# A change to a kernel

A Trainium2 kernel in raw Bass. Each change is traced through the code before it is run; then its result is given, and at the end why.

## The inputs

From the reference program:

~~~python
D_MODEL = 1024
BATCH = 1
SEQ = 512
DEPTH = 2
N_MIXERS = 2
EPS = 1e-6
M_HEADS = 8
M_QK_DIM = D_MODEL // (2 * M_HEADS)
M_V_DIM = D_MODEL // M_HEADS
M_CHUNK = 64
GATE_CAP = 15.0
M_IN = 2 * M_HEADS * M_QK_DIM + M_HEADS * M_V_DIM + D_MODEL + 2 * M_HEADS
A_HEAD_DIM = 64
A_Q_HEADS = D_MODEL // A_HEAD_DIM
A_KV_HEADS = 2
A_GROUP = A_Q_HEADS // A_KV_HEADS
WINDOW = 128
A_BLOCK = 128
A_IN = (A_Q_HEADS + 2 * A_KV_HEADS) * A_HEAD_DIM
D_FF = int(math.ceil(8 * D_MODEL / 3 / 128)) * 128
CONV_W = 3
N_MLSTM_LAYERS = (DEPTH + 1) // 2
N_ATTN_LAYERS = DEPTH // 2
kernel_name = "hybrid_mlstm_swa_sink_convffn"
_drawn_inputs = setup_inputs
def setup_inputs(seed: int = 0) -> dict:
    key = jax.random.key(seed)
    ks = jax.random.split(key, 24)
    nrm = lambda k, shape, s: jax.random.normal(k, shape, jnp.float32) * s
    LM, LA = N_MLSTM_LAYERS, N_ATTN_LAYERS
    f_bias = jnp.broadcast_to(jnp.linspace(3.0, 6.0, M_HEADS), (LM, M_HEADS)) + nrm(ks[2], (LM, M_HEADS), 0.1)
    i_bias = nrm(ks[3], (LM, M_HEADS), 0.1)
    gain = lambda k: 1.0 + nrm(k, (DEPTH, D_MODEL), 0.02)
    return {
        "x": nrm(ks[0], (BATCH, SEQ, D_MODEL), 1.0),
        "m_w_in": nrm(ks[1], (LM, D_MODEL, M_IN), D_MODEL ** -0.5),
        "m_gate_bias": jnp.stack([i_bias, f_bias], axis=1),
        "m_head_norm": 1.0 + nrm(ks[4], (LM, M_HEADS * M_V_DIM), 0.02),
        "m_w_out": nrm(ks[5], (LM, M_HEADS * M_V_DIM, D_MODEL), (M_HEADS * M_V_DIM) ** -0.5),
        "a_w_in": nrm(ks[6], (LA, D_MODEL, A_IN), D_MODEL ** -0.5),
        "a_b_in": nrm(ks[7], (LA, A_IN), 0.02),
        "a_sinks": nrm(ks[8], (LA, A_Q_HEADS), 0.5),
        "a_w_out": nrm(ks[9], (LA, A_Q_HEADS * A_HEAD_DIM, D_MODEL), (A_Q_HEADS * A_HEAD_DIM) ** -0.5),
        "a_b_out": nrm(ks[10], (LA, D_MODEL), 0.02),
        "norm_mix_pre": gain(ks[11]),
        "norm_mix_post": gain(ks[12]),
        "norm_ffn_pre": gain(ks[13]),
        "norm_ffn_post": gain(ks[14]),
        "f_w_up": nrm(ks[15], (DEPTH, D_MODEL, 2 * D_FF), D_MODEL ** -0.5),
        "f_conv_w": nrm(ks[16], (DEPTH, CONV_W, D_FF), CONV_W ** -0.5),
        "f_conv_b": nrm(ks[17], (DEPTH, D_FF), 0.02),
        "f_w_down": nrm(ks[18], (DEPTH, D_FF, D_MODEL), D_FF ** -0.5),
    }
def setup_inputs(seed=0):
    import zlib
    import numpy as np
    out = dict(_drawn_inputs(seed))
    spreads = {}
    factors = {'m_head_norm': 2.68, 'a_sinks': 7.666, 'norm_ffn_post': 3.2, 'f_conv_b': 3.316}
    for name, (base, spread) in spreads.items():
        noise = np.random.default_rng([zlib.crc32(name.encode()), seed]).standard_normal(out[name].shape)
        drawn = base * np.exp(spread * noise) if base else spread * noise
        out[name] = __import__('jax').numpy.asarray(drawn.astype(out[name].dtype))
    for name, factor in factors.items():
        out[name] = (out[name] * factor).astype(out[name].dtype)
    return out
~~~

## The kernel

This version passes the check below. Parts that the changes do not touch are left out, as marked.

~~~python
from contextlib import ExitStack
import concourse.bass as bass
from concourse import mybir
F32 = mybir.dt.float32
F32R = mybir.dt.float32r
BF16 = mybir.dt.bfloat16
ALU = mybir.AluOpType
ACT = mybir.ActivationFunctionType
P = 128
EPS = 1e-6
GATE_CAP = 15.0
MASKED = -1.0e30
# ... lines 13 to 15 left out
def trunk(nc, x, m_w_in, m_gate_bias, m_head_norm, m_w_out, a_w_in, a_b_in, a_sinks, a_w_out,
          a_b_out, norm_mix_pre, norm_mix_post, norm_ffn_pre, norm_ffn_post, f_w_up, f_conv_w,
          f_conv_b, f_w_down, out):
    S, D = x.shape[1], x.shape[2]
    NB = S // P
    KT = D // P
    FF = f_w_down.shape[1]
    FT = FF // P
    MH = m_gate_bias.shape[2]
    DK, DV = D // (2 * MH), D // MH
    DH = 64
    QH = a_sinks.shape[1]
    KVH = (a_w_in.shape[2] // DH - QH) // 2
# ... lines 29 to 31 left out
    HG = MH // 2
    AG = 4
    ASTEPS = QH // AG
    assert NB == 4 and KT == 8 and FT == 22 and MH == 8 and DV == P and DK == 64 and KVH == 2
    QK_UNITS, V_UNITS, O_UNITS = 2 * MH * DK // P, MH * DV * D // (P * D), D // P
# ... lines 37 to 41 left out
    G_MOUT = G_O + O_UNITS
    G_UP = [G_MOUT + KT, 0]
    G_DOWN = [G_UP[0] + 2 * FT, 0]
    G_AIN = G_DOWN[0] + FT
    A_UNITS = (QH + 2 * KVH) * DH // P
    A_TILE = [0, 1, 2, 3, KT, KT + 1, 4, 5, 6, 7]
    G_AOUT = G_AIN + A_UNITS
    G_UP[1] = G_AOUT + KT
    G_DOWN[1] = G_UP[1] + 2 * FT
    SLOT = [7] + [n % 4 for n in range(QK_UNITS + V_UNITS + O_UNITS)]
# ... lines 52 to 65 left out
        return counted(max(users, default=-1))
    def counted(g):
        return g + 1 + CREDIT
    with ExitStack() as ctx:
        def sb(name, shape, dt=F32):
            return ctx.enter_context(nc.sbuf_tensor(name, shape, dt))
        def sem(name):
            return ctx.enter_context(nc.semaphore(name))
        ps = ctx.enter_context(nc.psum_tensor("ps", [P, 8, HALF], F32))
# ... lines 75 to 77 left out
        act_hi = sb("act_hi", [P, KT, S], F32R)
        act_lo = sb("act_lo", [P, KT, S], F32R)
# ... lines 80 to 82 left out
        arena = sb("arena", [P, 64 * 256 + 40])
        KB = 256
        ident = sb("ident", [P, P])
# ... lines 86 to 108 left out
        asm = sb("asm", [P, 2, 6, AG])
# ... lines 110 to 117 left out
        gated = arena[:, Q:Q + 4 * KB].rearrange("p (k t) -> p k t", k=KT)
        K = Q + 16 * KB
        kw = arena[:, K:K + 8 * KB].rearrange("p (c f) -> p c f", c=NB)
        E = K + 8 * KB
        ew = arena[:, E:E + 4 * KB].rearrange("p (b t q) -> p b t q", b=2, t=HG)
        I = E + 4 * KB
        vec_rows = arena[:, I:I + 3 * P].rearrange("p (r f) -> p r f", r=3)
        itmp = arena[:, I:I + HG * DV1].rearrange("p (t q) -> p t q", t=HG)
        C = arena[:, I + HG * DV1:I + 2 * HG * DV1].rearrange("p (t q) -> p t q", t=HG)
        q_t = arena[:, 0:16 * KB].rearrange("p (k t) -> p k t", k=KT)
        k_t = arena[:, 16 * KB:18 * KB]
        v_t = arena[:, 18 * KB:20 * KB]
# ... lines 130 to 136 stand in the diff
        tmp = arena[:, 48 * KB:52 * KB]
        zn = arena[:, 52 * KB:60 * KB].rearrange("p (b f) -> p b f", b=2)
        hid_pair = [[w[:, 2, j * HALF:(j + 1) * HALF] for w in (w_hi, w_lo)] for j in range(2)]
        raw_in = [sem(f"raw_in{i}") for i in range(4)]
        w_hi_done, w_lo_done, w_used = sem("w_hi_done"), sem("w_lo_done"), sem("w_used")
        x_in = [sem(f"x_in{i}") for i in range(NB)]
        gain_in = sem("gain_in")
        vec_in, const_in, bout_in = sem("vec_in"), sem("const_in"), sem("bout_in")
        vec_mm, vec_done = sem("vec_mm"), sem("vec_done")
        out_done = sem("out_done")
        pool_done = sem("pool_done")
        act_chain, dve_chain = sem("act_chain"), sem("dve_chain")
        y_done, rs_post, rs_pre = sem("y_done"), sem("rs_post"), sem("rs_pre")
        yb_done, h_done = sem("yb_done"), sem("h_done")
        zn_done, zt_done, z_hi, z_lo = sem("zn_done"), sem("zt_done"), sem("z_hi"), sem("z_lo")
        cv0, cv1, cv2 = (sem(n) for n in ("cv0", "cv1", "cv2"))
        silu_done, hid_done = sem("silu_done"), sem("hid_done")
        hid_hi, hid_lo = sem("hid_hi"), sem("hid_lo")
        pj_used = sem("pj_used")
        tr_mm, gt_done, dsel_done, dec_mm, kt_mm, kw_done = (
            sem(n) for n in ("tr_mm", "gt_done", "dsel_done", "dec_mm", "kt_mm", "kw_done"))
        v_mm, v_done = sem("v_mm"), sem("v_done")
        row_ready = sem("row_ready")
        row_act = sem("row_act")
        u_mm, e_raw, e_exp, st_mm, w_done, n_mm, num_done, c_done, sq_done = (
            sem(n) for n in ("u_mm", "e_raw", "e_exp", "st_mm", "w_done", "n_mm", "num_done",
                             "c_done", "sq_done"))
        o_tanh, o_done = sem("o_tanh"), sem("o_done")
# ... lines 165 to 173 stand in the diff
            return (w_used, counted(G_V + 4 * half + 3)) if b == NB - 1 else (v_mm, 3 * half + b + 1)
        def products(n):
            last = [G_MOUT + KT, G_DOWN[0] + FT, G_AOUT + KT, G_DOWN[1] + FT][n // NB] - 1
            return (w_used, counted(last)) if n % NB == NB - 1 else (y_done, n - n // NB + 1)
# ... lines 178 to 202 stand in the diff
        def heads(bank, place, pr=slice(None)):
            three = ps[pr, bank, 0:(HG - 1) * DV1].rearrange("p (t v) -> p t v", v=DV1)
            last = head(bank, place, HG - 1, pr).unsqueeze(1)
            return [(slice(0, HG - 1), three), (slice(HG - 1, HG), last)]
        def a_bank(n):
            return (0, 1, 2, 3, 2, 3, 5, 6, 7, 5)[n]
        def pair(s, j):
            return s // ASTEPS, s % ASTEPS * 2 + j // KVH, j % KVH
        OUT_SPLITS = {0: [0, 1], 1: [2], 2: [3], 3: [4], 4: [5], 5: [6], 6: [7]}
        LAST = TURNS[-2:]
# ... lines 213 to 217 left out
        def _(sp):
            def load(g, src, dst=None):
                s = SLOT[g] % 4
                dst = raw[:, s] if dst is None else dst
                nc.sync.dma_start(dst, src).then_inc(raw_in[s], 16)
            def load_free(g):
                last = [q for q in range(g) if SLOT[q] % 4 == SLOT[g] % 4]
                if last:
                    sp.wait_ge(w_lo_done, counted(last[-1]))
            def gains(post, pre):
                if post is not None:
                    nc.sync.dma_start(g_post[:], post.partition_broadcast(P)).then_inc(gain_in, 16)
                if pre is not None:
                    nc.sync.dma_start(g_pre[:], pre.partition_broadcast(P)).then_inc(gain_in, 16)
# ... lines 232 to 285 left out
            sp.wait_ge(zn_done, NB)
# ... lines 287 to 290 left out
            def ffn_loads(l):
# ... lines 292 to 298 left out
                with sp.Fori(1, FT // 2) as i:
                    for j in range(4):
                        sp.wait_ge(w_lo_done, i * 4 + counted(up + j - 4))
# ... lines 302 to 307 left out
                with sp.Fori(1, (FT - TAIL) // 2) as i:
                    for j in range(2):
                        sp.wait_ge(w_lo_done, i * 2 + counted(down + j - 2))
# ... lines 311 to 316 left out
            sp.wait_ge(zn_done, 2 * NB)
# ... lines 318 to 331 left out
            sp.wait_ge(zn_done, 3 * NB)
# ... lines 333 to 342 left out
            sp.wait_ge(zn_done, 4 * NB)
# ... lines 344 to 351 left out
        def _(pool):
            nc.gpsimd.memset(raw[:, 3], 0.0).then_inc(pool_done, 1)
            nc.gpsimd.memset(ident[:], 1.0).then_inc(pool_done, 1)
# ... lines 355 to 364 left out
                                    channel_multiplier=-1).then_inc(pool_done, 1)
            nc.gpsimd.affine_select(out=band[:, P:], in_=band[:, P:], compare_op=ALU.is_ge,
                                    fill=MASKED, base=0, pattern=[[-1, P]],
                                    channel_multiplier=1).then_inc(pool_done, 1)
            pool.wait_ge(vec_done, 1)
            nc.gpsimd.tensor_scalar(hn_half[:], head_norm, 0.5, None, ALU.mult).then_inc(pool_done, 1)
            pool.wait_ge(pool_done, 9)
            for n in range(O_UNITS):
# ... lines 373 to 378 stand in the diff
            def link(ins):
                chain[0] += 1
                ins.then_inc(act_chain, 1)
                act.wait_ge(act_chain, chain[0])
            def split_hi(g):
                s = SLOT[g]
                act.wait_ge(raw_in[s % 4], landed(g))
                act.wait_ge(w_used, freed(g))
                nc.scalar.copy(w_hi[:, s], raw[:, s % 4]).then_inc(w_hi_done, 1)
# ... lines 388 to 392 left out
            def norm_post(n, b, bank, biased=False):
                if biased:
                    act.wait_ge(yb_done, b + 1)
                    src = tmp
                else:
                    act.wait_ge(*products(n))
                    src = ps[:, bank:bank + 2].rearrange("p a f -> p (a f)")
                if n >= 2:
                    act.wait_ge(h_done, n - 1)
                link(nc.scalar.activation(zn[:, b % 2], src, ACT.Square,
                                          accum_out=stat[:, b % 2, 0:1]))
                rsqrt_mean(b, 0).then_inc(rs_post, 1)
            def norm_pre(n, b):
                if n < NB:
                    act.wait_ge(x_in[b], 16)
                    if n >= 2:
                        act.wait_ge(zn_done, n - 1)
                else:
                    act.wait_ge(h_done, n - NB + 1)
                link(nc.scalar.activation(tmp, h[:, b], ACT.Square, accum_out=stat[:, b % 2, 2:3]))
                rsqrt_mean(b, 2).then_inc(rs_pre, 1)
# ... lines 414 to 434 left out
            act.wait_ge(w_used, counted(G_GATE))
# ... lines 436 to 525 left out
            def ffn(l):
                up, down = G_UP[l], G_DOWN[l]
                def hi_pair(i, t):
                    for q in range(2):
                        g = up + 2 * t + q
                        s = (2 * t + q) % 4
                        act.wait_ge(raw_in[s], i * 16 + landed(g))
                        act.wait_ge(w_used, i * 4 + counted(g - 4))
                        nc.scalar.copy(w_hi[:, 4 + s], raw[:, s]).then_inc(w_hi_done, 1)
                def conv(i, t):
                    f = i * 2 + t
                    act.wait_ge(w_used, i * 4 + counted(up + 2 * t))
                    nc.scalar.activation(cv[:, t], ps[:, 2 * t], ACT.Identity,
                                         scale=taps[l][:, 2, bass.ds(f, 1)],
                                         bias=taps[l][:, 3, bass.ds(f, 1)]).then_inc(cv0, 1)
                    act.wait_ge(cv2, i * 2 + (l * FT + t + 1))
                    nc.scalar.activation(cv[:, t], cv[:, t], ACT.Silu).then_inc(silu_done, 1)
                nc.scalar.preload_act_table(ACT.Silu)
                if l == 0:
                    act.wait_ge(vec_done, 1)
                with act.Fori(0, FT // 2 - 1) as i:
                    conv(i, 0)
                    hi_pair(i, 2)
                    conv(i, 1)
                    hi_pair(i, 3)
                for j in range(2):
                    split_hi(down + j)
                for j in range(2):
                    nc.scalar.copy(hid_pair[j][0], hid[:, j]).then_inc(hid_hi, 1)
                conv(FT // 2 - 1, 0)
                conv(FT // 2 - 1, 1)
                nc.scalar.preload_act_table_set(LN_EXP_SET)
                with act.Fori(0, (FT - TAIL) // 2 - 1) as i:
                    for j in range(2):
                        act.wait_ge(raw_in[j], i * 16 + landed(down + 2 + j))
                        act.wait_ge(w_used, i * 2 + counted(down + j))
                        nc.scalar.copy(w_hi[:, j], raw[:, j]).then_inc(w_hi_done, 1)
                        nc.scalar.copy(hid_pair[j][0], hid[:, bass.ds(i * 2 + (2 + j), 1)]
                                       .rearrange("p a t -> p (a t)")).then_inc(hid_hi, 1)
                for n in range(FT - TAIL, FT):
                    split_hi(down + n)
                    if n == FT - 1:
                        act.wait_ge(hid_done, (l + 1) * FT + 2)
                    nc.scalar.copy(act_hi[:, n - (FT - TAIL)], hid[:, n]).then_inc(hid_hi, 1)
# ... lines 570 to 584 left out
            for n in range(4, A_UNITS):
                split_hi(G_AIN + n)
            def probs(s):
                b, blk = s % 2, s // ASTEPS
                lo = P if blk == 0 else 0
                act.wait_ge(mx_done, s + 1)
                for j in range(AG):
                    nc.scalar.activation(sc[:, b, j, lo:], sc[:, b, j, lo:], ACT.Exp,
                                         bias=asm[:, b, 1, j:j + 1], accum_out=asm[:, b, 2, j:j + 1])
                nc.scalar.activation(asm[:, b, 3], asm[:, b, 3], ACT.Exp).then_inc(p_done, 1)
            def turned(s):
                b, blk = s % 2, s // ASTEPS
                act.wait_ge(pt_mm, s + 1)
# ... lines 598 to 603 stand in the diff
                act.wait_ge(t_mm, n + 1)
                nc.scalar.copy(act_hi[:, 4 * half:4 * half + 4, b * P:(b + 1) * P],
                               ps[:, turn_bank(n)].rearrange("p (k t) -> p k t", t=P)).then_inc(t_hi, 1)
            turns_hi = [0]
            def work(w):
                if w[0] == "y":
                    norm_post(2 * NB + w[1], w[1], 6, biased=True)
# ... lines 611 to 645 stand in the diff
        def _(dve):
            chain = [0]
            def link(ins):
                chain[0] += 1
                ins.then_inc(dve_chain, 1)
                dve.wait_ge(dve_chain, chain[0])
            def split_lo(g):
                s = SLOT[g]
                dve.wait_ge(w_hi_done, g + 1)
                nc.vector.tensor_tensor(w_lo[:, s], raw[:, s % 4], w_hi[:, s].bitcast(F32),
                                        ALU.subtract).then_inc(w_lo_done, 1)
            gains_in = [0]
            def norm_post(n, b, bank, biased=False):
                y = tmp if biased else ps[:, bank:bank + 2].rearrange("p a f -> p (a f)")
                if n > 3 * NB:
                    dve.wait_ge(h_done, n)
                dve.wait_ge(rs_post, n + 1)
                if n == 4 * NB - 1:
                    for half in range(2):
                        hs = slice(half * HALF, (half + 1) * HALF)
                        link(nc.vector.scalar_tensor_tensor(tmp[:, hs], y[:, hs], stat[:, b % 2, 1:2],
                                                            g_post[:, hs], ALU.mult, ALU.mult))
                        nc.vector.tensor_tensor(h[:, b, hs], h[:, b, hs], tmp[:, hs], ALU.add)\
                            .then_inc(h_done, 1)
                    return
                link(nc.vector.scalar_tensor_tensor(tmp, y, stat[:, b % 2, 1:2], g_post[:], ALU.mult, ALU.mult))
                nc.vector.tensor_tensor(h[:, b], h[:, b], tmp, ALU.add).then_inc(h_done, 1)
            def add_bias(b):
                dve.wait_ge(*products(2 * NB + b))
                if b == 0:
                    dve.wait_ge(bout_in, 16)
                nc.vector.tensor_tensor(tmp, ps[:, 6:8].rearrange("p a f -> p (a f)"), b_out, ALU.add)\
                    .then_inc(yb_done, 1)
            def norm_pre(n, b):
                dve.wait_ge(rs_pre, n + 1)
                if n >= 2 and n < NB:
                    dve.wait_ge(zt_done, n - 1)
                nc.vector.scalar_tensor_tensor(zn[:, b % 2], h[:, b], stat[:, b % 2, 3:4], g_pre[:],
                                               ALU.mult, ALU.mult).then_inc(zn_done, 1)
            def norm_lo(n, b, bank):
                dve.wait_ge(z_hi, n + 1)
                nc.vector.tensor_tensor(act_lo[:, :, b * P:(b + 1) * P],
                                        ps[:, bank:bank + 2].rearrange("p a (k t) -> p (a k) t", t=P),
                                        act_hi[:, :, b * P:(b + 1) * P].bitcast(F32),
                                        ALU.subtract).then_inc(z_lo, 1)
# ... lines 691 to 695 left out
            nc.vector.memset(v_tok[:, :, :, DV:DV1], 1.0).then_inc(w_lo_done, CREDIT)
# ... lines 697 to 713 left out
            nc.vector.tensor_scalar(gate_b[32:32 + MH, 1:2], gate_b[32:32 + MH, 0:1], 1.0 / GATE_CAP, None,
                                    ALU.mult).then_inc(row_ready, 1)
            def copy_qk(n):
                dve.wait_ge(w_used, counted(G_QK + n))
                nc.vector.tensor_copy(qk_t[:, n], ps[:, 1 + n % 2]).then_inc(pj_used, 1)
# ... lines 719 to 920 left out
            def ffn(l):
# ... lines 922 to 928 left out
                def conv(i, t):
# ... lines 930 to 936 left out
                    nc.vector.scalar_tensor_tensor(cv[:, t, 2:], ps[:, 2 * t, 0:S - 2],
                                                   taps[l][:, 0, bass.ds(f, 1)], cv[:, t, 2:],
                                                   ALU.mult, ALU.add).then_inc(cv2, 1)
                    dve.wait_ge(silu_done, i * 2 + n)
                    dve.wait_ge(w_used, i * 4 + counted(up + 2 * t + 1))
                    nc.vector.tensor_tensor(hid[:, bass.ds(f, 1)].rearrange("p a t -> p (a t)"),
                                            ps[:, 2 * t + 1], cv[:, t], ALU.mult).then_inc(hid_done, 1)
# ... lines 944 to 948 left out
                def lo_hid(n):
                    dve.wait_ge(hid_hi, l * FT + n + 1)
                    j = n - (FT - TAIL)
                    hi, lo = (act_hi[:, j], act_lo[:, j]) if j >= 0 else hid_pair[n]
                    nc.vector.tensor_tensor(lo, hid[:, n], hi.bitcast(F32),
                                            ALU.subtract).then_inc(hid_lo, 1)
# ... lines 955 to 960 left out
                with dve.Fori(0, (FT - TAIL) // 2 - 1) as i:
                    for j in range(2):
                        dve.wait_ge(w_hi_done, i * 2 + (down + 2 + j + 1))
                        nc.vector.tensor_tensor(w_lo[:, j], raw[:, j], w_hi[:, j].bitcast(F32),
                                                ALU.subtract).then_inc(w_lo_done, 1)
                        dve.wait_ge(hid_hi, i * 2 + (l * FT + 2 + j + 1))
                        nc.vector.tensor_tensor(hid_pair[j][1], hid[:, bass.ds(i * 2 + (2 + j), 1)]
                                                .rearrange("p a t -> p (a t)"),
                                                hid_pair[j][0].bitcast(F32),
                                                ALU.subtract).then_inc(hid_lo, 1)
# ... lines 971 to 989 left out
            def add_a_bias(n, part=0, lo=0, hi=S):
                if n >= 6 and part == 0:
                    dve.wait_ge(qb_mm, n - 5)
                else:
                    dve.wait_ge(w_used, counted(G_AIN + n))
                t = A_TILE[n]
                dst = [*[q_t[:, m] for m in range(KT)], k_t, v_t][t]
                nc.vector.tensor_scalar(dst[:, lo:hi], ps[:, a_bank(n), lo:hi],
                                        a_bias[:, t:t + 1], None, ALU.add).then_inc(pj_used, 1)
# ... lines 999 to 1007 left out
            def masked_max(s):
                b, blk = s % 2, s // ASTEPS
                lo = P if blk == 0 else 0
                dve.wait_ge(s_mm, s + 1)
                if s >= 2:
                    dve.wait_ge(pt_mm, s - 1)
                for j in range(AG):
                    _, t, g = pair(s, j)
                    h0 = t + KT * g
                    ins = nc.vector.tensor_tensor_reduce(
                        out=sc[:, b, j, lo:],
                        in0=ps[:, g, (t % 2) * 2 * P + lo:(t % 2 + 1) * 2 * P],
                        in1=band[:, lo:], scale=DH ** -0.5, scalar=sink[:, h0:h0 + 1],
                        op0=ALU.add, op1=ALU.max, accum_out=asm[:, b, 0, j:j + 1])
                link(ins)
                nc.vector.tensor_tensor(by_pair(asm[:, b, 3]), sink_cols(s), by_pair(asm[:, b, 0]),
                                        ALU.subtract)
                nc.vector.tensor_scalar(asm[:, b, 1], asm[:, b, 0], -1.0, None, ALU.mult)\
                    .then_inc(mx_done, 1)
            def inverse(s):
                b = s % 2
# ... lines 1029 to 1044 stand in the diff
                dve.wait_ge(t_hi, n + 1)
                at = (slice(None), slice(4 * half, 4 * half + 4), slice(b * P, (b + 1) * P))
                nc.vector.tensor_tensor(act_lo[at], ps[:, turn_bank(n)].rearrange("p (k t) -> p k t", t=P),
                                        act_hi[at].bitcast(F32), ALU.subtract).then_inc(t_lo, 1)
            turns_lo = [0]
            split_lo(G_AIN + 7)
            masked_max(0)
            for n in range(6, A_UNITS):
                if n < 8:
                    split_lo(G_AIN + n + 2)
# ... lines 1055 to 1067 stand in the diff
                    add_a_bias(6 + s, 1, S // 2, S)
# ... lines 1069 to 1090 stand in the diff
        def _(pe):
            def three(dst, pairs):
                n = len(pairs)
                for i, (lh, ll, rh, rl) in enumerate(pairs):
                    nc.tensor.matmul(dst, lh, rh, start=(i == 0), stop=False)
                    nc.tensor.matmul(dst, lh, rl, start=False, stop=False)
                    last = nc.tensor.matmul(dst, ll, rh, start=False, stop=(i == n - 1))
                return last
            def project(slot, bank, lo=0, hi=S):
                uh, ul = unit(slot)
                return three(ps[:, bank, lo:hi],
                             [(uh[:, k], ul[:, k], act_hi[:, k, lo:hi], act_lo[:, k, lo:hi])
                              for k in range(KT)])
            def turn_norm(n, b, bank):
                pe.wait_ge(zn_done, n + 1)
# ... lines 1106 to 1112 left out
            def gate_or_qk(g, lo, hi):
                pe.wait_ge(z_lo, hi // P)
                pe.wait_ge(w_lo_done, counted(g))
                n = g - G_QK
                if n >= 2:
                    pe.wait_ge(pj_used, n - 1)
# ... lines 1119 to 1127 left out
            for n in range(1, QK_UNITS):
                gate_or_qk(G_QK + n, 0, S)
                if n == 4:
                    pe.wait_ge(vec_in, 16 * (6 + KVH))
# ... lines 1132 to 1135 left out
            def v_unit(n):
                g, half, kp = G_V + n, n // 4, n % 4
                s = SLOT[g]
                pe.wait_ge(w_lo_done, counted(g))
# ... lines 1140 to 1166 left out
            for n in range(2, V_UNITS):
                c = n - 2
                if c < NB:
                    if c >= 2:
                        pe.wait_ge(kw_done, c - 1)
                    else:
                        pe.wait_ge(pj_used, QK_UNITS)
# ... lines 1174 to 1244 left out
            def out_part(c, bank, g0, ks, last):
                cs = slice(c * P, (c + 1) * P)
                for k in ks:
                    s = SLOT[g0 + k]
                    for half in range(2):
                        hs = slice(half * HALF, (half + 1) * HALF)
                        dst = ps[:, bank + half]
                        nc.tensor.matmul(dst, act_hi[:, k, cs], w_hi[:, s, hs], start=(k == 0), stop=False)
                        nc.tensor.matmul(dst, act_hi[:, k, cs], w_lo[:, s, hs], start=False, stop=False)
                        ins = nc.tensor.matmul(dst, act_lo[:, k, cs], w_hi[:, s, hs], start=False,
                                               stop=(k == KT - 1))
                    if last:
                        ins.then_inc(w_used, 1)
                if not last and k == KT - 1:
                    ins.then_inc(y_done, 1)
# ... lines 1260 to 1277 left out
            def ffn(l, blocks_done, turn_last):
                up, down = G_UP[l], G_DOWN[l]
                blocks_done(NB // 2)
                for n in range(4):
                    pe.wait_ge(w_lo_done, counted(up + n))
# ... lines 1283 to 1288 left out
                with pe.Fori(1, FT // 2) as i:
                    for t in range(2):
                        pe.wait_ge(hid_done, i * 2 + (l * FT + t + 1))
                        pe.wait_ge(w_lo_done, i * 4 + counted(up + 2 * t))
                        project(4 + 2 * t, 2 * t).then_inc(w_used, 1)
                        pe.wait_ge(w_lo_done, i * 4 + counted(up + 2 * t + 1))
                        project(5 + 2 * t, 2 * t + 1).then_inc(w_used, 1)
                def down_part(s, pair, b, half, start, stop):
# ... lines 1297 to 1299 left out
                    hi, lo = pair
# ... lines 1301 to 1303 left out
                for j in range(2):
                    pe.wait_ge(w_lo_done, counted(down + j))
# ... lines 1306 to 1312 left out
                with pe.Fori(0, (FT - TAIL) // 2 - 1) as i:
                    for j in range(2):
                        pe.wait_ge(w_lo_done, i * 2 + counted(down + 2 + j))
# ... lines 1316 to 1320 left out
                for b in range(NB):
                    for s in range(TAIL):
                        if b == 0:
                            n = FT - TAIL + s
                            pe.wait_ge(w_lo_done, counted(down + n))
# ... lines 1326 to 1338 left out
            for n, lo, hi in [(n, 0, S // 2) for n in range(4)] + [(n, S // 2, S) for n in range(4)] \
# ... lines 1340 to 1342 left out
                pe.wait_ge(w_lo_done, counted(g))
                if n >= 4:
                    pe.wait_ge(pj_used, QK_UNITS + n - 1)
# ... lines 1346 to 1351 left out
            def turn_values():
                pe.wait_ge(pj_used, QK_UNITS + 6)
# ... lines 1354 to 1356 left out
                ins.then_inc(va_mm, 1)
            def scores(s):
                blk = s // ASTEPS
                if s >= 1:
                    pe.wait_ge(mx_done, s)
                pe.wait_ge(pj_used, QK_UNITS + (5 if s < 2 else A_UNITS if s < 6 else A_UNITS + 4))
                lo = P if blk == 0 else 0
                for j in range(AG):
                    _, t, g = pair(s, j)
                    pr = slice(g * DH, (g + 1) * DH)
                    dst = ps[:, g, (t % 2) * 2 * P + lo:(t % 2 + 1) * 2 * P]
                    ins = nc.tensor.matmul(dst, q_t[pr, t, blk * P:(blk + 1) * P],
                                           k_t[pr, (blk - 1) * P + lo:(blk + 1) * P], start=True, stop=True)
# ... lines 1370 to 1376 stand in the diff
                    for kb in range(1 if blk == 0 else 0, 2):
                        ins = nc.tensor.transpose(ps[:, 2 + j // 2, ((j % 2) * 2 + kb) * P:
                                                     ((j % 2) * 2 + kb + 1) * P],
                                                  sc[:, b, j, kb * P:(kb + 1) * P], ident[:])
                ins.then_inc(pt_mm, 1)
# ... lines 1382 to 1413 stand in the diff
                if n == 9:
# ... lines 1415 to 1453 stand in the diff
def kernel(**inputs):
    import numpy as np
    import concourse.bacc as bacc
    from concourse.bass_utils import run_bass_kernel_spmd
    nc = bacc.Bacc("TRN2", target_bir_lowering=False, num_devices=1)
    arrays, args = {}, []
    for name in _INS:
        a = np.ascontiguousarray(inputs[name])
# ... lines 1462 to 1469 left out
~~~

## The check

Each version is built for the chip and then run in the instruction-level simulator with its race detector on. The run must end, and the outputs must be finite and agree with the reference within bounds. A version can fail by a data race, a semaphore race, a deadlock, NaN or inf, wrong values, a read of memory that it has not written, or a refusal by the build. The simulator fills memory that was never written with NaN and refuses most reads of bytes that still belong to an earlier tile.

## Change 1, to the kernel above

~~~diff
--- before.py
+++ after.py
@@ -130,7 +130,6 @@
         va = arena[:, 20 * KB:22 * KB].rearrange("p (c f) -> p c f", c=NB)
         sc = arena[:, 22 * KB:30 * KB].rearrange("p (b j k) -> p b j k", b=2, j=AG)
         p_t = arena[:, 30 * KB:38 * KB].rearrange("p (b j k) -> p b j k", b=2, j=AG)
-        o_tok = arena[:, 38 * KB:46 * KB].rearrange("p (b f) -> p b f", b=2)
         b_out = arena[:, 60 * KB:64 * KB]
         hid = arena[:, 0:44 * KB].rearrange("p (f t) -> p f t", f=FT)
         cv = arena[:, 44 * KB:48 * KB].rearrange("p (b t) -> p b t", b=2)
@@ -165,9 +164,10 @@
         fac_dve, fac_act = sem("fac_dve"), sem("fac_act")
         hs_done, ht_mm, gated_done, op_hi, op_lo = (
             sem(n) for n in ("hs_done", "ht_mm", "gated_done", "op_hi", "op_lo"))
-        va_mm, va_done, s_mm, mx_done, p_done, pt_mm, pt_done, pv_mm, o_tok_done = (
+        va_mm, va_done, s_mm, mx_done, p_done, pt_mm, pt_done, pv_mm, o_hi, o_lo = (
             sem(n) for n in ("va_mm", "va_done", "s_mm", "mx_done", "p_done", "pt_mm", "pt_done",
-                             "pv_mm", "o_tok_done"))
+                             "pv_mm", "o_hi", "o_lo"))
+        pn_done = sem("pn_done")
         qb_mm = sem("qb_mm")
         t_mm, t_hi, t_lo, inv_done = sem("t_mm"), sem("t_hi"), sem("t_lo"), sem("inv_done")
         def values(half, b):
@@ -178,25 +178,21 @@
         def block_work(s):
             c, i = s // ASTEPS, s % ASTEPS
             if c < NB:
-                return {0: [("out", c - 2, 3), ("y", c - 2), ("turn", "out", c - 1, 0)],
-                        1: [("out", c - 1, 0), ("post", c - 2), ("turn", "out", c - 1, 1)],
-                        2: [("out", c - 1, 1), ("pre", c - 2), ("turn", "norm", c - 2, 0)],
-                        3: [("out", c - 1, 2), ("turn", "norm", c - 2, 1)]}[i]
-            if i == 0:
-                return [("out", NB - 2, 3), ("y", NB - 2), ("turn", "out", NB - 1, 0),
-                        ("turn", "out", NB - 1, 1)]
-            return [("out", NB - 1, 0), ("out", NB - 1, 1), ("post", NB - 2), ("out", NB - 1, 2),
-                    ("pre", NB - 2), ("turn", "norm", NB - 2, 0), ("turn", "norm", NB - 2, 1),
-                    ("out", NB - 1, 3), ("y", NB - 1), ("post", NB - 1), ("pre", NB - 1),
-                    ("turn", "norm", NB - 1, 0), ("turn", "norm", NB - 1, 1)]
+                return {0: [("y", c - 2), ("out", c - 1, 0), ("turn", c - 3, 1)],
+                        1: [("out", c - 1, 1), ("post", c - 2)],
+                        2: [("out", c - 1, 2), ("pre", c - 2)],
+                        3: [("out", c - 1, 3), ("turn", c - 2, 0)]}[i]
+            return [("y", NB - 2), ("out", NB - 1, 0), ("mix", AT_STEPS - 1), ("turn", NB - 3, 1),
+                    ("post", NB - 2), ("out", NB - 1, 1), ("pre", NB - 2), ("out", NB - 1, 2),
+                    ("turn", NB - 2, 0), ("turn", NB - 2, 1), ("out", NB - 1, 3), ("y", NB - 1),
+                    ("post", NB - 1), ("pre", NB - 1), ("turn", NB - 1, 0), ("turn", NB - 1, 1)]
         AT_STEPS = NB * ASTEPS
-        WORK = [[w for w in block_work(s) if w[2 if w[0] == "turn" else 1] >= 0]
-                for s in range(AT_STEPS + 2)]
+        WORK = [[w for w in block_work(s) if w[1] >= 0] for s in range(AT_STEPS + 1)]
         TURNS = [w for ws in WORK for w in ws if w[0] == "turn"]
-        def turn_of(what, b, half):
-            return TURNS.index(("turn", what, b, half))
         def turn_bank(n):
-            return 5 if n < len(TURNS) - 6 else n - (len(TURNS) - 6)
+            return 5 - (n % 2 if n >= len(TURNS) - 4 else 0)
+        def mixed(s):
+            return ps[:, 4, s % 2 * 2 * P:(s % 2 + 1) * 2 * P]
         def head(bank, place, t, pr=slice(None)):
             bank, t = (bank, t) if t < HG - 1 else (5, place)
             return ps[pr, bank, t * DV1:(t + 1) * DV1]
@@ -373,6 +369,12 @@
                 pool.wait_ge(o_tanh, n + 1)
                 nc.gpsimd.tensor_scalar(o_sig[:, n], o_sig[:, n], hn_half[:, n:n + 1], hn_half[:, n:n + 1],
                                         ALU.mult, ALU.add).then_inc(o_done, 1)
+            for s in range(AT_STEPS):
+                b, lo = s % 2, P if s < ASTEPS else 0
+                pool.wait_ge(inv_done, s + 1)
+                nc.gpsimd.tensor_tensor(sc[:, b, :, lo:], sc[:, b, :, lo:],
+                                        asm[:, b, 5].unsqueeze(2).to_broadcast([P, AG, 2 * P - lo]),
+                                        ALU.mult).then_inc(pn_done, 1)
         @block.scalar
         def _(act):
             chain = [0]
@@ -598,6 +600,11 @@
                 lo = P if blk == 0 else 0
                 nc.scalar.copy(p_t[:, b, :, lo:], ps[:, 2:4].rearrange("p a (j k) -> p (a j) k", k=2 * P)
                                [:, :, lo:]).then_inc(pt_done, 1)
+            def mixed_hi(s):
+                blk, n = s // ASTEPS, s % ASTEPS
+                act.wait_ge(pv_mm, s + 1)
+                nc.scalar.copy(act_hi[:, 2 * n:2 * n + 2, blk * P:(blk + 1) * P],
+                               mixed(s).rearrange("p (t q) -> p t q", t=2)).then_inc(o_hi, 1)
             def turn_hi(b, half):
                 n = turns_hi[0]
                 turns_hi[0] += 1
@@ -611,35 +618,35 @@
                 elif w[0] == "post":
                     norm_pre(3 * NB + w[1], w[1])
                 elif w[0] == "turn":
-                    turn_hi(w[2], w[3])
+                    turn_hi(w[1], w[2])
+                elif w[0] == "mix":
+                    mixed_hi(w[1])
             probs(0)
-            for s in range(AT_STEPS + 2):
-                if 1 <= s <= AT_STEPS and s != ASTEPS + 1:
+            for s in range(AT_STEPS):
+                if s >= 1:
                     turned(s - 1)
-                if s >= AT_STEPS:
-                    for w in sorted(WORK[s], key=lambda w: s == AT_STEPS and w[0] == "y"):
-                        work(w)
-                        if w == ("post", NB - 2):
-                            split_hi(G_UP[1])
-                            split_hi(G_UP[1] + 1)
-                        if w == ("turn", "norm", NB - 2, 1):
-                            split_hi(G_UP[1] + 2)
-                        if w == ("post", NB - 1):
-                            split_hi(G_UP[1] + 3)
-                    continue
-                if s >= 1:
                     for w in WORK[s - 1]:
                         if w[0] in ("y", "post"):
                             work(w)
                 for k in OUT_SPLITS.get(s, []):
                     split_hi(G_AOUT + k)
-                if s == ASTEPS:
-                    turned(s)
+                if s >= 1:
+                    mixed_hi(s - 1)
                 if s + 1 < AT_STEPS:
                     probs(s + 1)
                 for w in WORK[s]:
                     if w[0] == "turn":
                         work(w)
+            turned(AT_STEPS - 1)
+            for w in WORK[AT_STEPS]:
+                work(w)
+                if w == ("post", NB - 2):
+                    split_hi(G_UP[1])
+                    split_hi(G_UP[1] + 1)
+                if w == ("turn", NB - 2, 1):
+                    split_hi(G_UP[1] + 2)
+                if w == ("post", NB - 1):
+                    split_hi(G_UP[1] + 3)
             ffn(1)
             ffn_norms(1)
         @block.vector
@@ -1029,16 +1036,12 @@
                 dve.wait_ge(p_done, s + 1)
                 link(nc.vector.tensor_tensor(asm[:, b, 4], asm[:, b, 2], asm[:, b, 3], ALU.add))
                 nc.vector.reciprocal(asm[:, b, 5], asm[:, b, 4]).then_inc(inv_done, 1)
-            def normalised(s):
-                b, blk, n = s % 2, s // ASTEPS, s % ASTEPS
-                dve.wait_ge(pv_mm, s + 1)
-                dve.wait_ge(inv_done, s + 1)
-                if n == 0 and blk >= 2:
-                    dve.wait_ge(t_mm, turn_of("out", blk - 2, 1) + 1)
-                o = o_tok[:, blk % 2].rearrange("p (h d) -> p h d", d=DH)[:, n * AG:(n + 1) * AG]
-                nc.vector.tensor_tensor(
-                    o, ps[:, 4, 0:AG * DH].rearrange("p (j d) -> p j d", j=AG),
-                    asm[:, b, 5].unsqueeze(2).to_broadcast([P, AG, DH]), ALU.mult).then_inc(o_tok_done, 1)
+            def mixed_lo(s):
+                blk, n = s // ASTEPS, s % ASTEPS
+                dve.wait_ge(o_hi, s + 1)
+                at = (slice(None), slice(2 * n, 2 * n + 2), slice(blk * P, (blk + 1) * P))
+                nc.vector.tensor_tensor(act_lo[at], mixed(s).rearrange("p (t q) -> p t q", t=2),
+                                        act_hi[at].bitcast(F32), ALU.subtract).then_inc(o_lo, 1)
             def turn_lo(b, half):
                 n = turns_lo[0]
                 turns_lo[0] += 1
@@ -1055,13 +1058,26 @@
                 add_a_bias(n, 0, 0, S // 2)
             dve.wait_ge(va_mm, 1)
             nc.vector.tensor_copy(va[:].rearrange("p c f -> p (c f)"), ps[:, 4]).then_inc(va_done, 1)
-            for s in range(AT_STEPS + 2):
-                if s < AT_STEPS:
-                    inverse(s)
+            def work(w):
+                if w[0] == "turn":
+                    turn_lo(w[1], w[2])
+                elif w[0] == "mix":
+                    mixed_lo(w[1])
+                elif w[0] == "y":
+                    add_bias(w[1])
+                elif w[0] == "post":
+                    norm_post(2 * NB + w[1], w[1], 6, biased=True)
+                elif w[0] == "pre":
+                    norm_pre(3 * NB + w[1], w[1])
+            for s in range(AT_STEPS):
+                inverse(s)
+                for w in WORK[s]:
+                    if w[0] == "y":
+                        work(w)
                 if s + 1 < AT_STEPS:
                     masked_max(s + 1)
-                if 1 <= s <= AT_STEPS:
-                    normalised(s - 1)
+                if s >= 1:
+                    mixed_lo(s - 1)
                 for k in OUT_SPLITS.get(s, []):
                     split_lo(G_AOUT + k)
                 if s < 4:
@@ -1069,22 +1085,18 @@
                 if s == 1:
                     gains(2)
                 for w in WORK[s]:
-                    if w == ("pre", NB - 2):
-                        split_lo(G_UP[1])
-                    if w == ("turn", "norm", NB - 2, 0):
-                        split_lo(G_UP[1] + 1)
-                    if w == ("post", NB - 1):
-                        split_lo(G_UP[1] + 2)
-                    if w[0] == "turn":
-                        turn_lo(w[2], w[3])
-                    elif w[0] == "y":
-                        add_bias(w[1])
-                    elif w[0] == "post":
-                        norm_post(2 * NB + w[1], w[1], 6, biased=True)
-                    elif w[0] == "pre":
-                        norm_pre(3 * NB + w[1], w[1])
-                    if w == ("pre", NB - 1):
-                        split_lo(G_UP[1] + 3)
+                    if w[0] != "y":
+                        work(w)
+            for w in WORK[AT_STEPS]:
+                if w == ("pre", NB - 2):
+                    split_lo(G_UP[1])
+                if w == ("turn", NB - 2, 0):
+                    split_lo(G_UP[1] + 1)
+                if w == ("post", NB - 1):
+                    split_lo(G_UP[1] + 2)
+                work(w)
+                if w == ("pre", NB - 1):
+                    split_lo(G_UP[1] + 3)
             ffn(1)
             ffn_norms(1)
         @block.tensor
@@ -1370,7 +1382,7 @@
                 ins.then_inc(s_mm, 1)
             def turn_probs(s):
                 b, blk = s % 2, s // ASTEPS
-                pe.wait_ge(p_done, s + 1)
+                pe.wait_ge(pn_done, s + 1)
                 if s >= 1:
                     pe.wait_ge(pt_done, s)
                 for j in range(AG):
@@ -1382,32 +1394,41 @@
             def mix(s):
                 b, blk = s % 2, s // ASTEPS
                 pe.wait_ge(pt_done, s + 1)
-                if s >= 1:
-                    pe.wait_ge(o_tok_done, s)
+                if s >= 2:
+                    pe.wait_ge(o_lo, s - 1)
                 else:
                     pe.wait_ge(va_done, 1)
-                for j in range(AG):
-                    g = pair(s, j)[2]
-                    for kb in range(1 if blk == 0 else 0, 2):
-                        ins = nc.tensor.matmul(ps[:, 4, j * DH:(j + 1) * DH],
-                                               p_t[:, b, j, kb * P:(kb + 1) * P],
-                                               va[:, blk - 1 + kb, g * DH:(g + 1) * DH],
+                probs_of = p_t[:, b].rearrange("p (t g) k -> p g t k", g=KVH)
+                for kb in range(1 if blk == 0 else 0, 2):
+                    for g in range(KVH):
+                        gs = slice(g * DH, (g + 1) * DH)
+                        ins = nc.tensor.matmul(mixed(s)[gs], va[:, blk - 1 + kb, gs],
+                                               probs_of[:, g, :, kb * P:(kb + 1) * P],
                                                start=(kb == 0 or blk == 0), stop=(kb == 1))
                 ins.then_inc(pv_mm, 1)
-            def turn(what, b, half):
-                n = turn_of(what, b, half)
-                if what == "out":
-                    pe.wait_ge(o_tok_done, (b + 1) * ASTEPS)
-                else:
-                    pe.wait_ge(zn_done, 3 * NB + b + 1)
+            def turn(b, half):
+                n = TURNS.index(("turn", b, half))
+                pe.wait_ge(zn_done, 3 * NB + b + 1)
                 free = [q for q in range(n) if turn_bank(q) == turn_bank(n)]
                 if free:
                     pe.wait_ge(t_lo, free[-1] + 1)
-                src = o_tok[:, b % 2] if what == "out" else zn[:, b % 2]
+                if turn_bank(n) == 4:
+                    pe.wait_ge(o_lo, AT_STEPS)
                 for k in range(4):
                     ins = nc.tensor.transpose(ps[:, turn_bank(n), k * P:(k + 1) * P],
-                                              src[:, (4 * half + k) * P:(4 * half + k + 1) * P], ident[:])
+                                              zn[:, b % 2, (4 * half + k) * P:(4 * half + k + 1) * P],
+                                              ident[:])
                 ins.then_inc(t_mm, 1)
+            def out(b, q):
+                pe.wait_ge(o_lo, b * ASTEPS + q + 1)
+                if b == 0:
+                    pe.wait_ge(w_lo_done, counted(G_AOUT + 2 * q + 1))
+                if q == 0:
+                    if b == 0:
+                        pe.wait_ge(pj_used, QK_UNITS + A_UNITS + 4)
+                    else:
+                        pe.wait_ge(yb_done, b)
+                out_part(b, 6, G_AOUT, range(2 * q, 2 * q + 2), b == NB - 1)
             scores(0)
             for n in range(6, A_UNITS):
                 pe.wait_ge(w_lo_done, counted(G_AIN + n))
@@ -1415,39 +1436,33 @@
                     pe.wait_ge(pj_used, QK_UNITS + 7)
                 project(SLOT[G_AIN + n], a_bank(n), 0, S // 2).then_inc(qb_mm, 1)
             turn_values()
-            for s in range(AT_STEPS + 2):
-                if s + 1 < AT_STEPS:
+            def work(w):
+                if w[0] == "turn":
+                    turn(w[1], w[2])
+                elif w[0] == "out":
+                    out(w[1], w[2])
+                elif w[0] == "mix":
+                    mix(w[1])
+            for s in range(AT_STEPS):
+                last = s + 1 == AT_STEPS
+                if not last:
                     scores(s + 1)
-                mix_first = s < AT_STEPS - 1
-                if 1 <= s and mix_first:
+                    if s >= 1:
+                        mix(s - 1)
+                for w in WORK[s]:
+                    work(w)
+                if last:
                     mix(s - 1)
-                if s == ASTEPS:
-                    turn_probs(s)
-                for w in WORK[s]:
-                    if w[0] == "turn" and w not in LAST:
-                        turn(*w[1:])
-                    if w[0] == "out":
-                        b, q = w[1], w[2]
-                        pe.wait_ge(t_lo, turn_of("out", b, q // 2) + 1)
-                        if b == 0:
-                            pe.wait_ge(w_lo_done, counted(G_AOUT + 2 * q + 1))
-                        if q == 0:
-                            if b == 0:
-                                pe.wait_ge(pj_used, QK_UNITS + A_UNITS + 4)
-                            else:
-                                pe.wait_ge(yb_done, b)
-                        for k in range(2 * q, 2 * q + 2):
-                            out_part(b, 6, G_AOUT, [k], b == NB - 1)
-                            if k == 2 * q + (s < AT_STEPS) and s <= AT_STEPS and not mix_first:
-                                mix(s - 1)
                 if s < 4:
                     pe.wait_ge(pj_used, QK_UNITS + A_UNITS + s // 3)
                     project(SLOT[G_AIN + 6 + s], a_bank(6 + s), S // 2, S).then_inc(w_used, 1)
-                if s < AT_STEPS and s != ASTEPS:
-                    turn_probs(s)
+                turn_probs(s)
+            for w in WORK[AT_STEPS]:
+                if w not in LAST:
+                    work(w)
             def turned_blocks(n):
                 pe.wait_ge(t_lo, len(TURNS) - 2 * (NB - n))
-            ffn(1, turned_blocks, lambda: [turn(*w[1:]) for w in LAST])
+            ffn(1, turned_blocks, lambda: [work(w) for w in LAST])
 _INS = ["x", "m_w_in", "m_gate_bias", "m_head_norm", "m_w_out", "a_w_in", "a_b_in", "a_sinks",
         "a_w_out", "a_b_out", "norm_mix_pre", "norm_mix_post", "norm_ffn_pre", "norm_ffn_post",
         "f_w_up", "f_conv_w", "f_conv_b", "f_w_down"]
~~~

### Trace

1. Hunks in order.
- `o_tok` view (arena 38–46 KB) removed.
- Semaphores: `o_tok_done` becomes `o_hi`, `o_lo`; `pn_done` added.
- `block_work`, `WORK`, `TURNS`, `turn_bank` rebuilt; `mixed(s)` names half `s % 2` of PSUM bank 4.
- Pool: 16 in-place multiplies of `sc` by `asm[:, b, 5]`.
- ACT: `mixed_hi`, new loop order.
- DVE: `normalised` replaced by `mixed_lo`, new order.
- PE: `turn_probs` waits `pn_done`; `mix` produces transposed output; `turn` handles `zn` only; `out` helper; new loop order.

2. Layout of the result. `pair(s, j)` gives tile 2n + j//2 and g = j%2. The old column was (4n+j)*64+d = tile*128 + g*64 + d, so after the transpose tile t held partition g*64+d. The new matmul writes `mixed(s)[gs]` from `va[:, blk-1+kb, gs]` (K=128, M=64) and `probs_of[:, g, :, ...]` (N = 2×128, order t then q). `mixed_hi` puts it in `act_hi[:, 2n:2n+2, block]`. The same values land in the same places. The output is [64,256] and the moving operand [128,2,128]: 256 elements each, one bank, start partitions 0 and 64, both legal column positions in the Trainium skill's TensorE page.

3. Do the accumulation flags survive? For blk ≥ 1 the order is kb0/g0 start, kb0/g1 start, kb1/g0, kb1/g1. The Trainium skill's PSUM page says a start clears bits per bank × written quadrant. g0 covers quadrants 0–1 and g1 covers 2–3, so neither opening clears the other. A start in half 0 clears the bits of half 1 but not its data, and that group is already finished. For blk 0 only kb=1 runs, with start=True. Closed.

4. Normalisation. Pool waits `inv_done, s + 1`; `inverse(s)` waited `p_done, s + 1`, so every Exp of that step is complete. PE waits `pn_done, s + 1` before transposing `sc[b]`. For blk 0, Pool touches columns 128.. only, and PE reads kb=1 only. Could `masked_max(s+2)` overwrite `sc[b]` early? It waits `pt_mm, s + 1`, after PE's read and so after Pool. Could `inverse(s+2)` overwrite `asm[b,5]` under Pool? It needs `p_done` s+3, hence `masked_max(s+2)`, hence the same chain. Both operands and the output are in SBUF, legal for GpSimd. The scale now enters before a linear product, so values agree.

5. WORK by hand. s=4: out(0,0). s=5..7: out(0,1..3). s=8: y0, out(1,0). s=9: out(1,1), post0. s=10: out(1,2), pre0. s=11: out(1,3), turn(0,0). s=12: y1, out(2,0), turn(0,1). s=15: out(2,3), turn(1,0). s=16: y2, out(3,0), mix 15, turn(1,1), post2, ..., turn(3,1). TURNS has 8 entries; banks are 5,5,5,5,5,4,5,4. `turned_blocks(2)` waits t_lo 4, covering blocks 0 and 1.

6. Deadlock at the first trips. PE s=0: scores(1), project, `turn_probs(0)`. DVE s=0: inverse(0), masked_max(1). ACT s=0: splits, probs(1). At s=1 PE does scores(2), work-free, project, turn_probs(1), but `if s >= 1: mix(s - 1)` places mix(0) after scores(2); it needs pt_done 1 from `turned(0)`, first in ACT s=1. ACT then does mixed_hi(0) and DVE mixed_lo(0). No cycle. Middle, s=8: add_bias(0) needs y_done 1 from out(0,3) at PE s=7; out(1,0) needs o_lo 5, made at DVE s=5.

7. Last trips. PE s=15: out(2,3), turn(1,0), mix(14), turn_probs(15). turn(1,0) needs zn_done 14, given by pre1 at DVE s=14, and t_lo 2. ACT s=15: turned(14), mixed_hi(14), turn_hi; then turned(15). WORK[16]: DVE y2 gives yb_done 3, PE out(3,0), mix(15), which needs pt_done 16 and o_lo 14. ACT norm_post(10), then mixed_hi(15), DVE mixed_lo(15). PE issues out(3,0) before turn(2,0), as before, so the G_UP split standing ahead of pre2 on DVE still has its `w_used` count. No wait there points backwards.

8. Early overwrite of `act_hi`/`act_lo`? The second-half projections at s=0..3 read columns 256:512. mixed_hi(0..7) writes columns 0:256, and all first halves precede `turn_values` on PE. mixed_hi(8) follows pv_mm 9, after the s=3 project in PE order. turn_hi on block b follows out(b,3): PE issues it earlier and TensorE matmuls complete in order. Closed.

9. `zn` and `tmp`. ACT norm_post(10) writes `zn[0]`; turn(0,1) was waited by turn_hi at ACT s=12. norm_post(11) writes `zn[1]` after turn_hi(1,1). add_bias(2) writes `tmp` after pre1 on DVE, which waited rs_pre. Closed.

10. Bytes in bank 4. mix(s) rewrites the half read by mixed_lo(s-2); `pe.wait_ge(o_lo, s - 1)` covers exactly that. mix(0) and mix(1) wait `va_done`. Turns 5 and 7 in bank 4 wait `o_lo, AT_STEPS`, and turn 7 also t_lo 6. Byte overlap is ordered.

11. Same bank, other half: is mix(s) ordered behind mixed_lo(s-1)? Take s=5. PE issues it in trip 6 after scores(7), which needs mx_done 7: masked_max(6) in DVE trip 5, just before mixed_lo(4). pt_done 6 comes from turned(5) in ACT trip 6, after mixed_hi(4), so the ACT read is ordered. The DVE read is not: inv_done 6 also precedes it, and the o_lo wait is 4. mixed_hi(5) against mixed_lo(4) is likewise unordered. The Trainium skill's PSUM page says two engines in one bank × quadrant collide even at disjoint columns when simultaneous.

12. Can they coincide in the run? After masked_max(6), DVE starts mixed_lo(4): 256 columns, one short instruction, its o_hi 5 made before probs(6). mix(5) still needs probs(6), four Exps of 256 columns plus one small Exp, then turned(5). By the ScalarE page each Exp is near 0.4–0.5 µs, about 2 µs in all, against a few tenths for mixed_lo. The two stay apart in time by a wide margin. At s=15 the yb_done 3 wait orders them outright. A detector judging banks purely by ordering would object; one judging bytes, or real overlap, would not. The passing code also places one head of several products in bank 5 at disjoint columns (`head`), though their waits are left out.

13. Weighing. Layout, flags, counts and buffer reuse close. The riskiest access is mixed_lo(s-1) beside mix(s) in bank 4: the bytes are disjoint, `pe.wait_ge(o_lo, s - 1)` protects the reused half, and the schedule separates the bank accesses. A bank conflict is the remaining possible fault. The forecast is a pass.

Verdict before the run: it passes the check (chance of passing: 70 in 100).

### Result

The version failed with a data race.

~~~text
PsumBankConflict: PSUM bank conflict (core 0): PE WRITE(ps) and the earlier DVE READ(ps) both use PSUM bank 4, partitions 0-31, and nothing orders them: the earlier instruction is DVE instruction #456 and engine PE is only synchronized with DVE instructions through #455.
Prior Instruction I-2221 : DVE TensorTensor wait:S[o_hi]>=1 out=[dt.float32r@act_lo_set:[[4096, 128], [512, 2], [1, 128]]] in=[dt.float32@ps_set+2048:[[4096, 128], [1, 256]], dt.float32@act_hi_set:[[4096, 128], [512, 2], [1, 128]]] op=AluOpType.subtract  update:S[o_lo]++1
Current Instruction I-5047 :  PE Matmult wait:S[va_done]>=1 out=[dt.float32@ps_set+2304:[[4096, 64], [1, 256]]] in=[dt.float32@arena_set+8832:[[16424, 128], [512, 2], [1, 128]], dt.float32@arena_set+5120:[[16424, 128], [1, 64]]] start_tensor_calc=True stop_tensor_calc=True tile_size=(128, 64) tile_position=(0, 0) 
~~~

## Trying a fix

Step 11 found this fault. The PE write at ps+2304, without an o_lo wait, is mix(1) in bank 4; the DVE read at ps+2048, #456 against the #455 known to PE, is mixed_lo(0). The cure: every mix(s) after the first waits for `o_lo` at s.

~~~diff
--- before.py
+++ after.py
@@ -1395,6 +1395,6 @@
                 b, blk = s % 2, s // ASTEPS
                 pe.wait_ge(pt_done, s + 1)
-                if s >= 2:
-                    pe.wait_ge(o_lo, s - 1)
+                if s >= 1:
+                    pe.wait_ge(o_lo, s)
                 else:
                     pe.wait_ge(va_done, 1)
~~~

mixed_lo(s-1) follows mixed_hi(s-1) through `o_hi`, so `o_lo` at s orders both reads of bank 4 before mix(s), and mixed_hi(s) behind them through `pv_mm`. The new wait could deadlock, but mixed_lo(s-1) stands in DVE trip s and mix(s) in PE trip s+1; for mix(15) it stands before the tail. The removed `o_tok_done` wait had the same count. A second fault hidden behind this one is the remaining risk. Chance of passing: 87 in 100.

The patched version passed the check.

The pass confirms that the check accepts the bank order; no chip ran the patched version. The patch cures the fault: `pe.wait_ge(o_lo, s)` also protects the half that `mix(s)` rewrites. It gives up the overlap of `mix(s)` with `mixed_lo(s-1)`, so the two halves of bank 4 no longer let those two run together. Speed was not timed. The printed code shows no other place to mend.

## Why change 1 failed

The rule is that two engines using one PSUM bank in the same 32-partition quadrant need an order between them, even at disjoint columns. It is the message's own rule, and the Trainium skill's PSUM page says such accesses collide when simultaneous, with error 1004 and wrong reads. Before the change, `pe.wait_ge(o_tok_done, s)` supplied the order. No chip ran this version, so whether these two would overlap in time there is not shown; by step 12's estimate the intervening Exps make it unlikely.

The trace in hindsight. The forecast of a pass was wrong, and step 12 is where it went wrong. Step 11 had found the unordered pair correctly for s=5: "The DVE read is not". Step 12 then dismissed it with estimated Exp times, "The two stay apart in time by a wide margin", and assumed that the race detector forgives an unordered pair that is far apart or touches other bytes. It even stated the opposite possibility, "A detector judging banks purely by ordering would object", and left it open. The check lists a data race among its failures, and the PSUM page's rule is to guard by bank × quadrant, not by address.

Step 10's "ordered" holds for bytes only. The appeal in step 12 to `head` and bank 5 closed nothing, since disjoint columns there say nothing of the waits. Step 13 leaned on the same timing. Step 6 also has a wrong count, without effect on the result: `products(8)` makes `add_bias(0)` wait `y_done` 7 (8 - 2 + 1), not 1, though the increment does come from out(0,3).

To carry over. When different engines use disjoint columns of one PSUM bank in the same 32-partition quadrant, as with halves for double buffering, check that each pair of their accesses is ordered, directly or through a chain of waits, reads against reads included; distance in estimated time and disjoint columns do not close it.
